# A change to a kernel

A Trainium2 kernel in Tile. Each change is traced through the code before it is run; then its result is given, and at the end why.

## The inputs

From the reference program:

~~~python
D_MODEL = 1024
BATCH = 1
SEQ = 256
DEPTH = 2
M_HEADS = 4
M_QK_DIM = 128
M_V_DIM = 256
M_QK_WIDTH = M_HEADS * M_QK_DIM
M_V_WIDTH = M_HEADS * M_V_DIM
M_CHUNK = 64
CONV_K = 4
A_Q_HEADS = 16
A_KV_HEADS = 4
A_HEAD_DIM = 64
A_GROUP = A_Q_HEADS // A_KV_HEADS
A_Q_WIDTH = A_Q_HEADS * A_HEAD_DIM
A_KV_WIDTH = A_KV_HEADS * A_HEAD_DIM
WINDOW = 128
N_BUCKETS = 32
MAX_DISTANCE = 128
D_FF = 4 * D_MODEL
EPS = 1e-6
IN_SIZES = (2 * M_QK_WIDTH, M_V_WIDTH, M_V_WIDTH, M_HEADS, M_HEADS,
            A_Q_WIDTH, A_KV_WIDTH, A_KV_WIDTH, D_MODEL, D_MODEL)
N_IN = sum(IN_SIZES)
kernel_name = "hybrid_mlstm_swa_sink_t5bias_sqrelu"
_drawn_inputs = setup_inputs
def setup_inputs(seed: int = 0) -> dict:
    key = jax.random.key(seed)
    ks = jax.random.split(key, 20)
    f32 = jnp.float32
    nrm = lambda k, shape, s: jax.random.normal(k, shape, f32) * s
    return {
        "x": nrm(ks[0], (BATCH, SEQ, D_MODEL), 1.0),
        "norm_mix_g": 1.0 + nrm(ks[1], (DEPTH, D_MODEL), 0.05),
        "w_in": nrm(ks[2], (DEPTH, D_MODEL, N_IN), D_MODEL ** -0.5),
        "conv_w": nrm(ks[3], (DEPTH, CONV_K, 2 * M_QK_WIDTH), CONV_K ** -0.5),
        "conv_b": nrm(ks[4], (DEPTH, 2 * M_QK_WIDTH), 0.02),
        "b_igate": nrm(ks[5], (DEPTH, M_HEADS), 0.1),
        "b_fgate": jnp.linspace(3.0, 6.0, M_HEADS, dtype=f32)[None] + nrm(ks[6], (DEPTH, M_HEADS), 0.1),
        "mlstm_norm_g": 1.0 + nrm(ks[7], (DEPTH, M_V_WIDTH), 0.05),
        "attn_sinks": nrm(ks[8], (DEPTH, A_Q_HEADS), 0.5),
        "rel_bias": nrm(ks[9], (N_BUCKETS, A_Q_HEADS), 0.5),
        "w_branch_m": nrm(ks[10], (DEPTH, M_V_WIDTH, D_MODEL), M_V_WIDTH ** -0.5),
        "w_branch_a": nrm(ks[11], (DEPTH, A_Q_WIDTH, D_MODEL), A_Q_WIDTH ** -0.5),
        "w_out": nrm(ks[12], (DEPTH, D_MODEL, D_MODEL), D_MODEL ** -0.5),
        "norm_mlp_g": 1.0 + nrm(ks[13], (DEPTH, D_MODEL), 0.05),
        "w_up": nrm(ks[14], (DEPTH, D_MODEL, D_FF), D_MODEL ** -0.5),
        "w_down": nrm(ks[15], (DEPTH, D_FF, D_MODEL), D_FF ** -0.5),
        "final_norm_g": 1.0 + nrm(ks[16], (D_MODEL,), 0.05),
    }
def setup_inputs(seed=0):
    import zlib
    import numpy as np
    out = dict(_drawn_inputs(seed))
    spreads = {}
    factors = {'conv_b': 8.0, 'b_igate': 64.0, 'mlstm_norm_g': 2.995, 'attn_sinks': 6.683}
    for name, (base, spread) in spreads.items():
        noise = np.random.default_rng([zlib.crc32(name.encode()), seed]).standard_normal(out[name].shape)
        drawn = base * np.exp(spread * noise) if base else spread * noise
        out[name] = __import__('jax').numpy.asarray(drawn.astype(out[name].dtype))
    for name, factor in factors.items():
        out[name] = (out[name] * factor).astype(out[name].dtype)
    return out
~~~

## The kernel

This version passes the check below.

~~~python
import math
from contextlib import ExitStack
import numpy as np
import concourse.bass as bass
import concourse.tile as tile
from concourse import mybir
from concourse._compat import with_exitstack
from concourse.masks import make_identity
F32 = mybir.dt.float32
F32R = mybir.dt.float32r
BF16 = mybir.dt.bfloat16
AF = mybir.ActivationFunctionType
ALU = mybir.AluOpType
P = 128
T = 256
D = 1024
KT = D // P
DEPTH = 2
EPS = 1e-6
N_IN = 6664
MV0, MO0, GATE0, AQ0, AK0, GA0, GB0 = 1024, 2048, 3072, 3080, 4104, 4616, 5640
NEG = -1.0e30
NB_BUCKETS = 32
MAXD = 128
D_FF = 4096
def t5_bucket(n):
    max_exact = NB_BUCKETS // 2
    n = np.maximum(n, 0)
    large = max_exact + (
        np.log(np.maximum(n, 1) / max_exact) / np.log(MAXD / max_exact) * (NB_BUCKETS - max_exact)
    ).astype(np.int32)
    large = np.minimum(large, NB_BUCKETS - 1)
    return np.where(n < max_exact, n, large).astype(np.int32)
@with_exitstack
def trunk(ctx: ExitStack, tc: tile.TileContext, x, norm_mix_g, w_in, conv_w, conv_b, b_igate, b_fgate,
          mlstm_norm_g, attn_sinks, rel_bias, w_branch_m, w_branch_a, w_out, norm_mlp_g, w_up, w_down,
          final_norm_g, out):
    nc = tc.nc
    const = ctx.enter_context(tc.tile_pool(name="const", bufs=1))
    wp = ctx.enter_context(tc.tile_pool(name="wp", bufs=1))
    act = ctx.enter_context(tc.tile_pool(name="act", bufs=1))
    ps = ctx.enter_context(tc.tile_pool(name="ps", bufs=1, space=bass.MemoryType.PSUM))
    dram = ctx.enter_context(tc.tile_pool(name="dram", bufs=1, space=bass.MemoryType.DRAM))
    E = mybir.EngineType
    ctx.enter_context(tc.manual_schedule(engines={E.PE, E.Activation, E.DVE, E.SP, E.Pool}))
    n_names = [0]
    def nm(s):
        n_names[0] += 1
        return f"{s}_{n_names[0]}"
    def psA():
        return ps.tile([P, 512], F32, tag="A", bufs=4, name=nm("pa"))
    def psB():
        return ps.tile([P, 512], F32, tag="B", bufs=4, name=nm("pb"))
    def tmp():
        return act.tile([P, 512], F32, tag="tmp", bufs=4, name=nm("tmp"))
    def small():
        return act.tile([P, 8], F32, tag="small", bufs=32, name=nm("sm"))
    def big8(shape=(P, 2, D), dtype=F32):
        return act.tile(list(shape), dtype, tag="big8", bufs=4, name=nm("b8"))
    def xT_tiles(tag):
        if tag == "big8":
            return big8((P, KT, T), F32R), big8((P, KT, T), F32R)
        return (act.tile([P, KT, T], F32R, tag=tag + "h", bufs=1, name=nm("xh")),
                act.tile([P, KT, T], F32R, tag=tag + "l", bufs=1, name=nm("xl")))
    N_RAW, N_SPL, AHEAD = 4, 7, 4
    pieces, pc, last_use, raws = [], {}, {}, {}
    n_dma, n_split = [0], [0]
    def piece(w, kt, c0):
        def load(raw):
            nc.sync.dma_start(raw[:, :1024], w[kt * P : (kt + 1) * P, c0 : c0 + 1024])
        pieces.append((load, 1024))
        return len(pieces) - 1
    def half_piece(w, k2, c0):
        def load(raw):
            nc.sync.dma_start(raw[:, :1024].rearrange("p (k c) -> p k c", k=2),
                              w[k2 * 256 : (k2 + 1) * 256, c0 : c0 + 512].rearrange("(k p) c -> p k c", p=P))
        pieces.append((load, 1024))
        return len(pieces) - 1
    def kv_piece(w, k2):
        def load(raw):
            rv = raw.rearrange("p (k c) -> p k c", k=2)
            wv = w[k2 * 256 : (k2 + 1) * 256, :].rearrange("(k p) c -> p k c", p=P)
            nc.sync.dma_start(rv[:, :, 0:512], wv[:, :, AK0 : AK0 + 512])
            nc.sync.dma_start(rv[:, :, 512:520], wv[:, :, GATE0 : GATE0 + 8])
        pieces.append((load, 1040))
        return len(pieces) - 1
    def pump_dma():
        j = n_dma[0]
        if j < len(pieces):
            raws[j] = wp.tile([P, 1040], F32, tag="raw", bufs=N_RAW, name=nm("raw"))
            pieces[j][0](raws[j])
            n_dma[0] += 1
    los = []
    def pump_lo():
        for j in los:
            raw, n = raws.pop(j), pieces[j][1]
            hi, lo = pc[j]
            nc.vector.tensor_tensor(lo[:, :n], raw[:, :n], hi[:, :n].bitcast(F32), op=ALU.subtract)
            pump_dma()
        los.clear()
    def pump_lo_part(a, b):
        for j in los:
            hi, lo = pc[j]
            nc.vector.tensor_tensor(lo[:, a:b], raws[j][:, a:b], hi[:, a:b].bitcast(F32), op=ALU.subtract)
    def pump_lo_done():
        for j in los:
            raws.pop(j)
            pump_dma()
        los.clear()
    def pump_hi(s, target):
        while n_split[0] <= min(target, len(pieces) - 1):
            j = n_split[0]
            if j >= N_SPL and last_use[j - N_SPL] >= s:
                return
            if j not in raws:
                return
            raw, n = raws[j], pieces[j][1]
            hi = wp.tile([P, 1040], F32R, tag="hi", bufs=N_SPL, name=nm("hi"))
            lo = wp.tile([P, 1040], F32R, tag="lo", bufs=N_SPL, name=nm("lo"))
            nc.scalar.copy(hi[:, :n], raw[:, :n])
            pc[j] = (hi, lo)
            los.append(j)
            n_split[0] += 1
    def pump_split(s, target):
        while True:
            n0 = n_split[0]
            pump_hi(s, target)
            pump_lo()
            if n_split[0] == n0:
                return
    slots = []
    side = {}
    def slot(units, post=()):
        slots.append((units, list(post)))
        i = len(slots) - 1
        for need, _ in units:
            for p_ in need:
                last_use[p_] = i
        return i
    late, limits, tails = {}, {}, {}
    def at(i, f):
        side.setdefault(i, []).append(f)
    last = {}
    def at_last(i, f):
        last.setdefault(i, []).append(f)
    def at_late(i, f):
        late.setdefault(i, []).append(f)
    def run_slots():
        for s, (units, post) in enumerate(slots):
            for f in side.get(s, ()):
                f()
            need = [p_ for n, _ in units for p_ in n]
            target = (max(need) if need else n_split[0] - 1 - AHEAD) + AHEAD
            target = min(target, limits.get(s, target))
            pump_hi(s, target)
            for f in late.get(s, ()):
                f()
            pump_lo()
            pump_split(s, target)
            for f in last.get(s, ()):
                f()
            for _, emit in units:
                emit()
            for f in post:
                f()
    def xs(st, key, xT, pid, kt, tt, hf, first, last, w0=0, n=512):
        def emit():
            xh, xl = st[xT]
            wh, wl = pc[pid]
            b = st[key][:, :n]
            s = slice(tt * P, (tt + 1) * P)
            c = slice(w0 + hf * 512, w0 + hf * 512 + n)
            nc.tensor.matmul(b, xh[:, kt, s], wh[:, c], start=first, stop=False)
            nc.tensor.matmul(b, xh[:, kt, s], wl[:, c], start=False, stop=False)
            nc.tensor.matmul(b, xl[:, kt, s], wh[:, c], start=False, stop=last)
        return ([pid], emit)
    def ws(st, key, half, xT, pid, kt, wc, first, last):
        def emit():
            xh, xl = st[xT]
            wh, wl = pc[pid]
            o = st[key][:, half * T : (half + 1) * T]
            c = slice(wc, wc + P)
            nc.tensor.matmul(o, wh[:, c], xh[:, kt, :], start=first and half == 0, stop=False, skip_group_check=True)
            nc.tensor.matmul(o, wh[:, c], xl[:, kt, :], start=False, stop=False, skip_group_check=True)
            nc.tensor.matmul(o, wl[:, c], xh[:, kt, :], start=False, stop=last, skip_group_check=True)
        return ([pid], emit)
    def call(f):
        return ([], f)
    def xs_group(st, bkey, xT, w, c0, head="k", tail="k", k0=0, first=True, last=True, alloc=True):
        pid = [piece(w, k0 + k, c0) for k in range(8)]
        start = len(slots)
        tails[start] = tail
        def u(k, tt, hf):
            return xs(st, (bkey, tt, hf), xT, pid[k], k, tt, hf, first and k == 0, last and k == 7)
        for g, order in ((0, head), (4, tail)):
            ks = range(g, g + 4)
            if order == "k":
                sl = [[u(k, tt, hf) for tt in (0, 1) for hf in (0, 1)] for k in ks]
            elif order == "t":
                sl = [[u(k, tt, hf) for k in kk for hf in (0, 1)] for tt in (0, 1) for kk in (ks[:2], ks[2:])]
            elif order == "th":
                sl = [[u(k, tt, hf) for k in ks] for tt in (0, 1) for hf in (0, 1)]
            elif order == "ht":
                sl = [[u(k, tt, hf) for k in ks] for hf in (0, 1) for tt in (0, 1)]
            for x_ in sl:
                slot(x_)
        if alloc:
            at(start, lambda: st.update({(bkey, tt, hf): psA() for tt in (0, 1) for hf in (0, 1)}))
        return start
    def ws_slot(st, bkey, xT, w, kt, c0, alloc=psA):
        pid = piece(w, kt, c0)
        i = slot([ws(st, (bkey, m // 2), m % 2, xT, pid, kt, m * P, kt == 0, kt == KT - 1) for m in range(8)])
        if kt == 0:
            at(i, lambda: st.update({(bkey, m): alloc() for m in range(4)}))
        return i
    def ws_group(st, bkey, xT, w, c0, tail="b", head="k"):
        start = len(slots)
        tails[start] = tail
        pid = [piece(w, kt, c0) for kt in range(KT)]
        def u(k, b, hf):
            return ws(st, (bkey, b), hf, xT, pid[k], k, (2 * b + hf) * P, k == 0, k == KT - 1)
        for g, order in ((0, head), (4, tail)):
            ks = range(g, g + 4)
            if order == "k":
                for k in ks:
                    slot([u(k, b, hf) for b in range(4) for hf in range(2)])
            elif order == "p":
                for kk in (ks[:2], ks[2:]):
                    for bb in ((0, 1), (2, 3)):
                        slot([u(k, b, hf) for b in bb for k in kk for hf in range(2)])
            else:
                for b in range(4):
                    slot([u(k, b, hf) for k in ks for hf in range(2)])
        at(start, lambda: st.update({(bkey, b): psA() for b in range(4)}))
        return start
    def after(i, f):
        slots[i][1].append(f)
    def by_bank(s, f):
        for i, (tt, hf) in enumerate(((0, 0), (0, 1), (1, 0), (1, 1))):
            after(s + 4 + i if tails[s] != "k" else s + 7, lambda tt=tt, hf=hf: f(tt, hf))
    def by_ws_bank(s, f):
        for b in range(4):
            after(s + 4 + b if tails[s] != "k" else s + 7, lambda b=b: f(b))
    def evac_split(pt, hi, lo, scale=None):
        if scale is None:
            nc.scalar.copy(hi, pt)
            nc.vector.tensor_tensor(lo, pt, hi.bitcast(F32), op=ALU.subtract)
        else:
            nc.scalar.activation(hi, pt, AF.Copy, scale=scale)
            nc.vector.scalar_tensor_tensor(lo, pt, scale, hi.bitcast(F32), op0=ALU.mult, op1=ALU.subtract)
    def transpose_half(src, xT, tt, hf, scale=None):
        pt = psB()
        for j in range(4):
            nc.tensor.transpose(pt[:, j * P : (j + 1) * P], src[:, j * P : (j + 1) * P], ident)
        s = (slice(None), slice(4 * hf, 4 * hf + 4), slice(tt * P, (tt + 1) * P))
        evac_split(pt.rearrange("p (k t) -> p k t", k=4), xT[0][s], xT[1][s], scale)
    def hc(hf):
        return slice(hf * 512, (hf + 1) * 512)
    class Norm:
        def __init__(self, tt):
            self.tt = tt
            self.ss = small()
            self.xn = {}
        def square(self, hf, eng="act"):
            j = tmp()
            xs_ = X[:, self.tt, hc(hf)]
            a = self.ss[:, hf : hf + 1]
            if eng == "act":
                nc.scalar.activation(j, xs_, AF.Square, scale=1.0 / 32, accum_out=a)
            else:
                nc.vector.tensor_tensor_reduce(j, xs_, xs_, 1.0 / D, 0.0, op0=ALU.mult, op1=ALU.add, accum_out=a)
        def rstd(self):
            ms, self.r = small(), small()
            nc.vector.tensor_scalar(ms[:, :1], self.ss[:, 0:1], EPS, self.ss[:, 1:2], op0=ALU.add, op1=ALU.add)
            nc.gpsimd.tensor_tensor(self.r[:, :1], ms[:, :1], mhalf[:, :1], op=ALU.pow)
        def scale(self, hf, g):
            self.xn[hf] = tmp()
            nc.vector.scalar_tensor_tensor(self.xn[hf], X[:, self.tt, hc(hf)], self.r[:, :1], g(hf), op0=ALU.mult,
                                           op1=ALU.mult)
        def tr(self, hf, xT):
            transpose_half(self.xn[hf], xT, self.tt, hf)
    X = const.tile([P, 2, D], F32, name="X")
    xv = x[0].rearrange("(t p) d -> p t d", p=P)
    gtiles = {}
    def load_g(key, src):
        t = act.tile([P, D], F32, tag="g", bufs=1, name=nm("g"))
        nc.gpsimd.dma_start(t, src.partition_broadcast(P))
        gtiles[key] = t
    def g_of(key):
        return lambda hf: gtiles[key][:, hc(hf)]
    ident = const.tile([P, P], F32, name="ident")
    identb = const.tile([P, P], BF16, name="identb")
    mhalf = const.tile([P, 1], F32, name="mhalf")
    ones = const.tile([P, 1], F32, name="ones")
    mask = const.tile([P, P], BF16, name="mask")
    sel = const.tile([P, 4], F32R, name="sel")
    Rs = const.tile([P, 384], F32R, name="Rs")
    cw = const.tile([P, 80], F32, name="cw")
    gb_bias = const.tile([P, 2, 8], F32, name="gb_bias")
    sink = const.tile([P, 2, 16], F32, name="sink")
    nsink = const.tile([P, 2, 16], F32, name="nsink")
    biasT = const.tile([P, 16, T], F32, name="biasT")
    vm = const.tile([P, 2, 4, 257], F32, name="vm")
    S0 = {}
    N_WARM = (26, 16, 8)
    def small_loads():
        S0["b8"] = big8()
        rows = S0["rows"] = S0["b8"][:80, 0, 0:P]
        rb = S0["rb"] = const.tile([NB_BUCKETS, 16], F32, name="rb")
        nc.sync.dma_start(rb, rel_bias)
        for l in range(DEPTH):
            nc.sync.dma_start(gb_bias[:, l, 0:4], b_igate[l].partition_broadcast(P))
            nc.sync.dma_start(gb_bias[:, l, 4:8], b_fgate[l].partition_broadcast(P))
            nc.sync.dma_start(sink[:, l, :], attn_sinks[l].partition_broadcast(P))
            nc.sync.dma_start(rows[40 * l : 40 * l + 32, :], conv_w[l].rearrange("j (m c) -> (j m) c", c=P))
            nc.sync.dma_start(rows[40 * l + 32 : 40 * l + 40, :], conv_b[l].rearrange("(m c) -> m c", c=P))
    def setup_start():
        grow = big8()[:8, 0, 0:P]
        nc.sync.dma_start(X[:, 0, 0:512], xv[:, 0, 0:512])
        nc.sync.dma_start(X[:, 0, 512:], xv[:, 0, 512:])
        nc.sync.dma_start(grow, norm_mix_g[0].rearrange("(k c) -> k c", c=P))
        for i in range(N_RAW):
            if i == 3:
                nc.sync.dma_start(X[:, 1, :], xv[:, 1, :])
            pump_dma()
        small_loads()
        nc.vector.memset(mhalf, -0.5)
        nc.vector.memset(ones, 1.0)
        j = small()
        nc.scalar.activation(j[:, 0:1], mhalf, AF.Exp)
        make_identity(nc, ident)
        nc.vector.memset(mask, 0.0)
        pw = psA()
        for _ in range(N_WARM[0]):
            nc.tensor.matmul(pw[:, :P], mask, mask, start=True, stop=True)
        pg = psA()
        nc.tensor.transpose(pg[:, :8], grow, ident[:8, :8])
        S0["gcol"] = const.tile([P, KT], F32, name="gcol")
        S0["pg"], S0["pw"] = pg, pw
        for _ in range(N_WARM[1]):
            nc.tensor.matmul(pw[:, :P], mask, mask, start=True, stop=True)
    def setup_small():
        nc.vector.tensor_copy(identb, ident)
        nc.gpsimd.affine_select(
            out=mask, in_=mask, pattern=[[1, P]], compare_op=ALU.is_ge, fill=NEG, base=0, channel_multiplier=-1)
        nc.gpsimd.memset(vm[:, :, :, 256:257], 1.0)
        z = tmp()
        nc.gpsimd.memset(z, 0.0)
        nc.scalar.copy(Rs, z[:, 0:384])
        for r in (0, 32):
            nc.gpsimd.affine_select(out=z[r : r + 32, 0:4], in_=z[r : r + 32, 0:4], pattern=[[-1, 4]],
                                    compare_op=ALU.not_equal, fill=1.0, base=0, channel_multiplier=1)
        nc.scalar.copy(sel, z[:, 0:4])
    def setup_cols():
        pt = psB()
        nc.tensor.transpose(pt[:, :80], S0["rows"], ident[:80, :80])
        nc.vector.tensor_copy(cw, pt[:, :80])
        pt = psB()
        nc.tensor.transpose(pt[:16, :NB_BUCKETS], S0["rb"], ident[:NB_BUCKETS, :NB_BUCKETS])
        nc.vector.tensor_scalar(nsink, sink, -1.0, None, op0=ALU.mult)
        rbT = const.tile([16, NB_BUCKETS], F32, name="rbT")
        nc.vector.tensor_scalar(rbT, pt[:16, :NB_BUCKETS], -1.0, None, op0=ALU.mult)
        Et = S0["b8"][:16, 1, 0:384]
        nc.gpsimd.memset(Et, -NEG)
        bk = t5_bucket(np.arange(P))
        nc.gpsimd.tensor_copy(Et[:, 127 : 127 + 16], rbT[:, 0:16])
        for b in range(16, NB_BUCKETS):
            idx = np.nonzero(bk == b)[0]
            if len(idx):
                lo, n = int(idx[0]), len(idx)
                nc.gpsimd.tensor_copy(Et[:, 127 + lo : 127 + lo + n], rbT[:, b : b + 1].to_broadcast([16, n]))
        ed = dram.tile([16, 384], F32, name="ed")
        nc.gpsimd.dma_start(ed, Et)
        S0["ed"], S0["tz"] = ed, [big8((P, 8, T)) for _ in range(2)]
    def load_bias(q):
        ed, tz = S0["ed"], S0["tz"][q // 2][:, q % 2 * 4 : q % 2 * 4 + 4, :]
        nc.sync.dma_start(tz, bass.AP(ed.tensor, ed.offset + q * 4 * 384, [[1, P], [384, 4], [1, T]]))
    def setup_bias(q):
        tz = S0["tz"][q // 2]
        rev = bass.AP(tz.tensor, tz.offset + (q % 2) * 4 * T + T - 1, [list(tz.ap[0]), [T, 4], [-1, T]])
        nc.scalar.copy(biasT[:, 4 * q : 4 * q + 4, :], rev)
    def boundary(st_prev, bkey, prev, st, xkey, nxt, gkey, xtag):
        def add(tt, hf):
            nc.vector.tensor_tensor(X[:, tt, hc(hf)], X[:, tt, hc(hf)], st_prev[(bkey, tt, hf)], op=ALU.add)
        N = {}
        def s0():
            N[0] = Norm(0)
            add(0, 0)
            N[0].square(0)
        def s1():
            add(0, 1)
            N[0].square(1)
            N[0].rstd()
            N[0].scale(0, g_of(gkey))
            N[0].scale(1, g_of(gkey))
        def s2():
            N[1] = Norm(1)
            add(1, 0)
        after(prev, s0)
        after(prev + 1, s1)
        after(prev + 2, s2)
        def mid(hf):
            if hf == 0:
                st[xkey] = xT_tiles(xtag)
            N[0].tr(hf, st[xkey])
        slots[prev + 3][0].insert(2, call(lambda: mid(0)))
        slots[prev + 3][0].insert(4, call(lambda: mid(1)))
        k3 = slots[nxt + 1][0][-1][0][0]
        def s3():
            add(1, 1)
            N[1].square(0)
            pump_hi(nxt, k3)
            N[1].square(1)
            pump_lo_part(0, 512)
            N[1].rstd()
            pump_lo_part(512, 1024)
            pump_lo_done()
            N[1].scale(0, g_of(gkey))
            N[1].scale(1, g_of(gkey))
        after(prev + 3, s3)
        limits[nxt] = limits[nxt + 1] = k3
        slots[nxt + 1][0].insert(2, call(lambda: N[1].tr(0, st[xkey])))
        slots[nxt + 1][0].insert(4, call(lambda: N[1].tr(1, st[xkey])))
    def first_norm(st, xtag, nxt):
        xh, xl = st["hT"] = xT_tiles(xtag)
        N = [Norm(0), Norm(1)]
        gcol, xn, pts = S0["gcol"], {}, {}
        def scale(tt, hf):
            xn[tt, hf] = tmp()
            nc.vector.tensor_scalar(xn[tt, hf], X[:, tt, hc(hf)], N[tt].r[:, :1], None, op0=ALU.mult)
        def tr(tt, hf):
            pts[tt, hf] = psB()
            for j in range(4):
                nc.tensor.transpose(pts[tt, hf][:, j * P : (j + 1) * P], xn[tt, hf][:, j * P : (j + 1) * P], ident)
        def hi(tt, ks):
            for k in ks:
                nc.scalar.activation(xh[:, k, tt * P : (tt + 1) * P], pts[tt, k // 4][:, k % 4 * P : (k % 4 + 1) * P],
                                     AF.Copy, scale=gcol[:, k : k + 1])
        def lo(tt, ks):
            for k in ks:
                s = slice(tt * P, (tt + 1) * P)
                nc.vector.scalar_tensor_tensor(xl[:, k, s], pts[tt, k // 4][:, k % 4 * P : (k % 4 + 1) * P],
                                               gcol[:, k : k + 1], xh[:, k, s].bitcast(F32), op0=ALU.mult,
                                               op1=ALU.subtract)
        N[0].square(0)
        N[0].square(1, "dve")
        N[0].rstd()
        nc.scalar.copy(gcol, S0["pg"][:, :8])
        pump_hi(0, 0)
        scale(0, 0)
        tr(0, 0)
        for _ in range(N_WARM[2]):
            nc.tensor.matmul(S0["pw"][:, :P], mask, mask, start=True, stop=True)
        pump_lo_part(0, 512)
        hi(0, (0, 1))
        lo(0, (0, 1))
        pump_lo_part(512, 1024)
        pump_lo_done()
        pump_hi(0, 1)
        hi(0, (2, 3))
        pump_lo()
        lo(0, (2, 3))
        pump_hi(0, 2)
        N[1].square(0)
        N[1].square(1)
        pump_lo()
        N[1].rstd()
        scale(0, 1)
        pump_hi(0, 3)
        scale(1, 0)
        pump_lo()
        scale(1, 1)
        def tr_all(tt, hf):
            tr(tt, hf)
            hi(tt, range(4 * hf, 4 * hf + 4))
            lo(tt, range(4 * hf, 4 * hf + 4))
        for i in range(4):
            limits[nxt + i] = 3 + max(0, i - 1)
        slots[nxt + 1][0].insert(2, call(lambda: tr_all(1, 0)))
        slots[nxt + 2][0].insert(1, call(lambda: tr_all(0, 1)))
        slots[nxt + 2][0].insert(4, call(lambda: tr_all(1, 1)))
    def mixer(l, ta, tb):
        w = w_in[l]
        st = {}
        s_mv = xs_group(st, "mv", "hT", w, MV0, head="t")
        def mv_evac(tt, hf):
            o = vm[:, tt, 2 * hf : 2 * hf + 2, 0:256]
            i = st[("mv", tt, hf)].rearrange("p (h c) -> p h c", h=2)
            if hf:
                nc.vector.tensor_copy(o, i)
            else:
                nc.scalar.copy(o, i)
        by_bank(s_mv, mv_evac)
        s_kv = len(slots)
        for k2 in range(4):
            pid = kv_piece(w, k2)
            units = []
            for kk in range(2):
                kt, w0 = 2 * k2 + kk, kk * 520
                f, e = kt == 0, kt == 7
                units += [ws(st, "kk", m, "hT", pid, kt, w0 + m * P, f, e) for m in range(2)]
                units += [xs(st, ("kv", tt), "hT", pid, kt, tt, 0, f, e, w0=w0 + 256, n=264) for tt in range(2)]
            slot(units)
        at(s_kv, lambda: st.update({("kv", 0): psA(), ("kv", 1): psA(), "kk": psA()}))
        def kv_evac():
            va = st["va"] = act.tile([P, 2, 256], F32, tag="va", bufs=1, name=nm("va"))
            gt = st["gt"] = act.tile([P, 2, 8], F32, tag="gt", bufs=1, name=nm("gt"))
            st["kraw"] = tmp()
            nc.scalar.copy(st["kraw"], st["kk"])
            for tt in range(2):
                nc.vector.tensor_tensor(gt[:, tt, :], st[("kv", tt)][:, 256:264], gb_bias[:, l, :], op=ALU.add)
                nc.vector.tensor_copy(va[:, tt, :], st[("kv", tt)][:, 0:256])
        after(s_kv + 3, kv_evac)
        def k_split():
            kh = st["kh"] = act.tile([P, 4, T], F32R, tag="kh", bufs=1, name=nm("kh"))
            kl = st["kl"] = act.tile([P, 4, T], F32R, tag="kl", bufs=1, name=nm("kl"))
            kr = st["kraw"].rearrange("p (a t) -> p a t", a=2)
            for par in range(2):
                src = kr[par * 64 : par * 64 + 64]
                own, oth = slice(par * 64, par * 64 + 64), slice(64 - par * 64, 128 - par * 64)
                khv, klv = (t[:, 2 * par : 2 * par + 2, :] for t in (kh, kl))
                for d in (own, oth):
                    nc.scalar.copy(khv[d], src)
                    nc.gpsimd.tensor_tensor(klv[d], src, khv[own].bitcast(F32), op=ALU.subtract)
        s_aq = ws_group(st, "aq", "hT", w, AQ0)
        def aq_evac(i):
            if i % 2 == 0:
                st[("q", i // 2)] = big8((P, 8, T), F32R)
            t = st[("q", i // 2)].rearrange("p (b a) t -> p b a t", b=2)
            bi = st[("aq", i)].rearrange("p (m t) -> p m t", m=2)
            h0 = 2 * (i % 2)
            for par in range(2):
                r = slice(par * 64, par * 64 + 64)
                nc.scalar.activation(t[r, par, h0 : h0 + 2, :], bi[r], AF.Copy, scale=-0.125)
            for par in range(2):
                r, o = slice(par * 64, par * 64 + 64), slice(64 - par * 64, 128 - par * 64)
                nc.vector.scalar_tensor_tensor(t[o, par, h0 : h0 + 2, :], bi[r], -0.125,
                                               t[r, par, h0 : h0 + 2, :].bitcast(F32), op0=ALU.mult,
                                               op1=ALU.subtract)
        for i in range(4):
            after(s_aq + (4 + i if tails[s_aq] != "k" else 7), lambda i=i: aq_evac(i))
        at(s_aq + 1, k_split)
        def s24():
            return act.tile([P, 2, 4], F32, tag="small", bufs=32, name=nm("sm"))
        def gates1():
            gt = st["gt"]
            f = gt[:, :, 4:8]
            e, z, z2, q, mn, a1, a2, a3 = (s24() for _ in range(8))
            g = nc.gpsimd
            nc.vector.scalar_tensor_tensor(a1, f, -1.0, f, op0=ALU.mult, op1=ALU.min)
            nc.scalar.activation(e, a1, AF.Exp)
            nc.vector.tensor_scalar(mn, f, 0.0, None, op0=ALU.min)
            g.tensor_scalar(a2, e, 2.0, None, op0=ALU.add)
            nc.vector.reciprocal(a3, a2)
            g.tensor_tensor(z, e, a3, op=ALU.mult)
            g.tensor_tensor(z2, z, z, op=ALU.mult)
            g.tensor_scalar(q, z2, 1.0 / 15, 1.0 / 13, op0=ALU.mult, op1=ALU.add)
            for k in (11, 9, 7, 5, 3, 1):
                qm, qn = s24(), s24()
                g.tensor_tensor(qm, q, z2, op=ALU.mult)
                g.tensor_scalar(qn, qm, 1.0 / k, None, op0=ALU.add)
                q = qn
            qm, qn = s24(), s24()
            g.tensor_tensor(qm, q, z, op=ALU.mult)
            g.tensor_scalar(qn, qm, -2.0, None, op0=ALU.mult)
            lf = st["lf"] = act.tile([P, 2, 4], F32, tag="lf", bufs=1, name=nm("lf"))
            g.tensor_tensor(lf, qn, mn, op=ALU.add)
        def gates2():
            pg = psB()
            for tt in range(2):
                nc.tensor.transpose(pg[:4, tt * P : (tt + 1) * P], st["lf"][:, tt, :], ident)
                nc.tensor.transpose(pg[:4, T + tt * P : T + (tt + 1) * P], st["gt"][:, tt, 0:4], ident)
            G = big8((P, 4, 512))
            LT, R = G[:4, 0, :], G[:4, 3, 0:384]
            nc.vector.tensor_copy(LT, pg[:4, :])
            B, A, M, NMr = G[:4, 1, 0:T], G[:4, 1, T:], G[:4, 2, 0:T], G[:4, 2, T:]
            st["gv"] = (R, B, A, M, NMr)
            for tt in range(2):
                s = slice(tt * P, (tt + 1) * P)
                nc.vector.tensor_tensor_scan(B[:, s], ones[:4, :].to_broadcast([4, P]), LT[:, s], 0.0, op0=ALU.mult, op1=ALU.add)
            nc.vector.tensor_tensor(A, LT[:, T:], B, op=ALU.subtract)
        def gates2b():
            R, B, A, M, NMr = st["gv"]
            m1 = act.tile([4, 1], F32, tag="m1", bufs=1, name=nm("m1"))
            nc.vector.tensor_tensor_scan(M[:, 0:P], A[:, 0:P], A[:, 0:P], 0.0, op0=ALU.max, op1=ALU.max)
            nc.vector.tensor_tensor(m1, B[:, P - 1 : P], M[:, P - 1 : P], op=ALU.add)
            nc.vector.tensor_tensor_scan(M[:, P:T], A[:, P:T], A[:, P:T], m1, op0=ALU.max, op1=ALU.max)
        def gates2c():
            R, B, A, M, NMr = st["gv"]
            nc.vector.tensor_scalar(R[:, 0:P], M[:, 0:P], -1.0, None, op0=ALU.mult)
            nc.vector.tensor_scalar(R[:, P : 2 * P], M[:, P:T], -1.0, B[:, P - 1 : P], op0=ALU.mult, op1=ALU.add)
            nc.vector.tensor_scalar(R[:, 2 * P :], M[:, P:T], -1.0, None, op0=ALU.mult)
            nc.vector.scalar_tensor_tensor(NMr, B, -1.0, M, op0=ALU.mult, op1=ALU.subtract)
            nc.scalar.copy(Rs[0:4, :], R)
            nc.vector.tensor_tensor(Rs[32:36, :], R, Rs[0:4, :].bitcast(F32), op=ALU.subtract)
            st["A"], st["NMr"] = A, NMr
        def gates3():
            pc_ = psB()
            for tt in range(2):
                s = slice(tt * P, (tt + 1) * P)
                nc.tensor.transpose(pc_[:, tt * 8 : tt * 8 + 4], st["A"][:, s], ident[:4, :4])
                nc.tensor.transpose(pc_[:, tt * 8 + 4 : tt * 8 + 8], st["NMr"][:, s], ident[:4, :4])
            cols = st["cols"] = act.tile([P, 2, 8], F32, tag="cols", bufs=1, name=nm("cols"))
            guard = st["guard"] = act.tile([P, 2, 4], F32, tag="guard", bufs=1, name=nm("guard"))
            pcv = pc_[:, :16].rearrange("p (t c) -> p t c", t=2)
            nc.vector.tensor_copy(cols, pcv)
            nc.scalar.activation(guard, pcv[:, :, 4:8], AF.Exp)
        at_late(s_aq + 1, gates1)
        at_last(s_aq + 8, gates2)
        at_last(s_aq + 9, gates2b)
        at_last(s_aq + 10, gates2c)
        at(s_aq + 14, gates3)
        s_qk = ws_group(st, "qk", "hT", w, 0, tail="k", head="p")
        def cwc(j, m):
            return cw[:, 40 * l + j * 8 + m : 40 * l + j * 8 + m + 1]
        def qk_evac(i):
            if i == 0:
                st["raw"] = big8((P, 8, T))
                st["qkT"] = big8((P, 8, T))
            b = st[("qk", i)].rearrange("p (m t) -> p m t", m=2)
            o = st["raw"][:, 2 * i : 2 * i + 2, :]
            if i % 2:
                nc.vector.tensor_copy(o, b)
            else:
                nc.scalar.copy(o, b)
        for i in range(4):
            after(s_qk + (4 + i if tails[s_qk] != "k" else 7), lambda i=i: qk_evac(i))
        def conv(m):
            raw, y = st["raw"], st["qkT"]
            for s in (1, 2, 3):
                nc.vector.scalar_tensor_tensor(y[:, m, s:], raw[:, m, : T - s], cwc(3 - s, m), y[:, m, s:],
                                               op0=ALU.mult, op1=ALU.add)
        def conv0(m):
            raw, y = st["raw"], st["qkT"]
            nc.scalar.activation(y[:, m, :], raw[:, m, :], AF.Identity, bias=cwc(4, m), scale=cwc(3, m))
        def silu(i):
            y = st["qkT"][:, 2 * i : 2 * i + 2, :]
            th = tmp().rearrange("p (m t) -> p m t", m=2)
            nc.scalar.activation(th, y, AF.Tanh, scale=0.5)
            nc.vector.scalar_tensor_tensor(y, th, 1.0, y, op0=ALU.add, op1=ALU.mult)
        s_mo = xs_group(st, "mo", "hT", w, MO0, tail="th")
        for m in range(8):
            at_last(s_mo + 2 * m, lambda m=m: conv0(m))
            at_late(s_mo + 2 * m + 1, lambda m=m: conv(m))
        s_gb = None
        def mo_evac(tt, hf):
            if (tt, hf) == (0, 0):
                st["mo_t"] = big8()
            nc.scalar.activation(st["mo_t"][:, tt, hc(hf)], st[("mo", tt, hf)], AF.Tanh, scale=0.5)
        by_bank(s_mo, mo_evac)
        def mo_g(tt, hf):
            o = st["mo_t"][:, tt, hc(hf)]
            nc.vector.scalar_tensor_tensor(o, o, 1.0, gtiles["gm"][:, hc(hf)], op0=ALU.add, op1=ALU.mult)
        def gate(key, c0):
            s = ws_group(st, key, "hT", w, c0, tail="k")
            def evac(b):
                if b == 0:
                    st[key + "_t"] = big8((P, 4, 512))
                nc.scalar.activation(st[key + "_t"][:, b, :], st[(key, b)], AF.Tanh, scale=0.5)
            by_ws_bank(s, evac)
            return s
        s_gb = gate("gb", GB0)
        s_ga = gate("ga", GA0)
        for i in range(4):
            at_late(s_mo + 4 * i + 6, lambda i=i: silu(i))
            at_last(s_gb + i, lambda i=i: mo_g(i // 2, i % 2))
        s_ba = ws_group(st, "ba", "haT", w_branch_a[l], 0)
        def ba_evac(b):
            if b == 0:
                st["y"] = big8((P, 4, 512))
            nc.vector.scalar_tensor_tensor(st["y"][:, b, :], st["gb_t"][:, b, :], 1.0, st[("ba", b)],
                                           op0=ALU.add, op1=ALU.mult)
        by_ws_bank(s_ba, ba_evac)
        def att1(h):
            g = h // 4
            q, kh, kl = st[("q", h // 8)][:, h % 2 * 4 + h % 8 // 2, :], st["kh"], st["kl"]
            gk = g % 2 * 2 + g // 2
            sp = psB()
            nc.tensor.matmul(sp[:, 0:P], q[:, 0:P], kh[:, gk, 0:P], start=True, stop=False, skip_group_check=True)
            nc.tensor.matmul(sp[:, 0:P], q[:, 0:P], kl[:, gk, 0:P], start=False, stop=True, skip_group_check=True)
            nc.tensor.matmul(sp[:, P : 3 * P], q[:, P:T], kh[:, gk, :], start=False, stop=False, skip_group_check=True)
            nc.tensor.matmul(sp[:, P : 3 * P], q[:, P:T], kl[:, gk, :], start=False, stop=True, skip_group_check=True)
            L = act.tile([P, 384], F32, tag="L", bufs=4, name=nm("L"))
            nmx, sm = small(), small()
            sk, nsk = sink[:, l, h : h + 1], nsink[:, l, h : h + 1]
            nc.vector.tensor_tensor_reduce(L[:, 0:P], sp[:, 0:P], biasT[:, h, P:T], 1.0, nsk, op0=ALU.add,
                                           op1=ALU.min, accum_out=nmx[:, 0:1])
            nc.vector.tensor_tensor_reduce(L[:, P:384], sp[:, P:384], biasT[:, h, :], 1.0, nsk, op0=ALU.add,
                                           op1=ALU.min, accum_out=nmx[:, 1:2])
            nc.scalar.activation(L[:, 0:P], L[:, 0:P], AF.Exp, scale=-1.0, bias=nmx[:, 0:1], accum_out=sm[:, 0:1])
            nc.scalar.activation(L[:, P:384], L[:, P:384], AF.Exp, scale=-1.0, bias=nmx[:, 1:2], accum_out=sm[:, 1:2])
            nc.scalar.activation(sm[:, 2:4], nmx[:, 0:2], AF.Exp, bias=sk)
            st[("att", h)] = (L, sm)
        def att2(h):
            L, sm = st[("att", h)]
            dn = small()
            nc.vector.tensor_tensor(dn[:, 0:2], sm[:, 0:2], sm[:, 2:4], op=ALU.add)
            nc.vector.reciprocal(dn[:, 2:4], dn[:, 0:2])
            nc.gpsimd.tensor_scalar(L[:, 0:P], L[:, 0:P], dn[:, 2:3], None, op0=ALU.mult)
            nc.gpsimd.tensor_scalar(L[:, P:384], L[:, P:384], dn[:, 3:4], None, op0=ALU.mult)
        def att3(h):
            L, _ = st[("att", h)]
            tp = psB()
            for j in range(3):
                nc.tensor.transpose(tp[:, j * P : (j + 1) * P], L[:, j * P : (j + 1) * P], ident)
            PT = act.tile([P, 384], F32, tag="PT", bufs=4, name=nm("PT"))
            if h in (0, 14):
                nc.vector.tensor_copy(PT, tp[:, 0:384])
            else:
                nc.scalar.copy(PT, tp[:, 0:384])
            st[("att", h)] = PT
        def att4(h0):
            g = h0 // 4
            if h0 == 0:
                st["haT"] = xT_tiles(tb)
            st["pv"] = psB()
            pv, va, haT = st["pv"], st["va"], st["haT"]
            vs = slice(g * 64, (g + 1) * 64)
            for h in range(h0, h0 + 4):
                c = slice((h % 4 // 2) * T, (h % 4 // 2 + 1) * T)
                hs = slice((h % 2) * 64, (h % 2) * 64 + 64)
                o, PT = pv[hs, c], st[("att", h)]
                nc.tensor.matmul(o, va[:, 0, vs], PT[:, 0:T], start=(h < h0 + 2), stop=False, skip_group_check=True)
                nc.tensor.matmul(o[:, P:T], va[:, 1, vs], PT[:, T:384], start=False, stop=True, skip_group_check=True)
            evac_split(pv.rearrange("p (m t) -> p m t", m=2), haT[0][:, 2 * g : 2 * g + 2, :],
                       haT[1][:, 2 * g : 2 * g + 2, :])
        heads_at = (2, 3, 3, 4, 5, 6, 6, 7, 8, 9, 10, 12, 14, 20, 20, 22)
        for h in range(16):
            at_late(s_qk + heads_at[h], lambda h=h: att1(h))
        steps = [(heads_at[h] + j, 4 - j, f, h) for h in range(16) for j, f in ((1, att2), (3, att3))]
        steps += [(heads_at[h + 3] + 4, 0, att4, h) for h in range(0, 16, 4)]
        for i, _, f, h in sorted(steps, key=lambda t: (t[0], t[1], t[3])):
            at(s_qk + i, lambda f=f, h=h: f(h))
        sc = 0.25 * 128.0 ** -0.5
        def mem1(h):
            cols, qk = st["cols"], st["qkT"]
            pw = psB()
            nc.tensor.matmul(pw[:, :384], sel[:, h : h + 1].to_broadcast([P, P]), Rs, start=True, stop=False,
                             skip_group_check=True)
            nc.tensor.matmul(pw[:, 0:P], identb, mask, start=False, stop=False, skip_group_check=True)
            nc.tensor.matmul(pw[:, T:384], identb, mask, start=False, stop=True, skip_group_check=True)
            W = act.tile([P, 384], F32, tag="L", bufs=4, name=nm("W"))
            nc.scalar.activation(W[:, 0:T], pw[:, 0:T], AF.Exp, bias=cols[:, 0, h : h + 1])
            nc.scalar.activation(W[:, T:384], pw[:, T:384], AF.Exp, bias=cols[:, 1, h : h + 1])
            sp = psB()
            nc.tensor.matmul(sp[:, 0:T], qk[:, 4 + h, 0:P], qk[:, h, :], start=True, stop=True,
                             skip_group_check=True)
            nc.tensor.matmul(sp[:, T:384], qk[:, 4 + h, P:T], qk[:, h, P:T], start=False, stop=True,
                             skip_group_check=True)
            nc.vector.scalar_tensor_tensor(W, sp[:, :384], sc, W, op0=ALU.mult, op1=ALU.mult)
            st[("W", h)] = W
        def mem2(h):
            W, guard, mo = st[("W", h)], st["guard"], st["mo_t"]
            pns = []
            for tt in range(2):
                pn = psB()
                nc.tensor.matmul(pn[:, :257], W[:, tt * P : (tt + 1) * P], vm[:, 0, h, :], start=True, stop=(tt == 0))
                if tt:
                    nc.tensor.matmul(pn[:, :257], W[:, T:384], vm[:, 1, h, :], start=False, stop=True)
                pns.append(pn)
            rr, s2, rs = small(), small(), small()
            for tt in range(2):
                pn, dd = pns[tt], small()
                nc.vector.tensor_scalar(dd[:, 1:2], pn[:, 256:257], -1.0, guard[:, tt, h : h + 1], op0=ALU.mult,
                                        op1=ALU.max)
                nc.vector.tensor_scalar(dd[:, 0:1], pn[:, 256:257], dd[:, 1:2], None, op0=ALU.max)
                nc.vector.reciprocal(rr[:, tt : tt + 1], dd[:, 0:1])
                j = tmp()
                nc.scalar.activation(j[:, :256], pn[:, :256], AF.Square, scale=rr[:, tt : tt + 1],
                                     accum_out=s2[:, tt : tt + 1])
            nc.vector.tensor_scalar(s2[:, 2:4], s2[:, 0:2], 4.0 / 256, 4.0 * EPS, op0=ALU.mult, op1=ALU.add)
            nc.gpsimd.tensor_tensor(rs[:, 0:2], s2[:, 2:4], mhalf.to_broadcast([P, 2]), op=ALU.pow)
            st[("mem", h)] = (pns, rr, rs)
        def mem3(h):
            pns, rr, rs = st[("mem", h)]
            mo = st["mo_t"]
            nc.vector.tensor_tensor(rs[:, 2:4], rs[:, 0:2], rr[:, 0:2], op=ALU.mult)
            for tt in range(2):
                o = mo[:, tt, h * 256 : (h + 1) * 256]
                nc.vector.scalar_tensor_tensor(o, pns[tt][:, :256], rs[:, 2 + tt : 3 + tt], o, op0=ALU.mult,
                                               op1=ALU.mult)
        for h in range(4):
            at(s_ga + 2 * h + 1, lambda h=h: mem1(h))
            at_late(s_ga + 2 * h + 2, lambda h=h: mem2(h))
            at(s_ga + 2 * h + 4, lambda h=h: mem3(h))
        def hm_tr(tt, hf):
            if (tt, hf) == (0, 0):
                st["hmT"] = xT_tiles(ta)
            transpose_half(st["mo_t"][:, tt, hc(hf)], st["hmT"], tt, hf)
        for i in range(4):
            at(s_ba + (1, 3, 4, 5)[i], lambda i=i: hm_tr(i // 2, i % 2))
        s_bm = ws_group(st, "bm", "hmT", w_branch_m[l], 0)
        def y_part(b):
            if b == 0:
                st["yT"] = xT_tiles(tb)
            t, yy = tmp(), st["y"][:, b, :]
            nc.vector.scalar_tensor_tensor(t, st["ga_t"][:, b, :], 1.0, st[("bm", b)], op0=ALU.add, op1=ALU.mult)
            nc.vector.tensor_tensor(yy, yy, t, op=ALU.add)
            evac_split(yy.rearrange("p (m t) -> p m t", m=2), st["yT"][0][:, 2 * b : 2 * b + 2, :],
                       st["yT"][1][:, 2 * b : 2 * b + 2, :], scale=0.5)
        by_ws_bank(s_bm, y_part)
        s_wo = xs_group(st, "wo", "yT", w_out[l], 0, tail="th")
        at(s_kv, lambda: load_g("gm", mlstm_norm_g[l]))
        at_late(s_ga + 3, lambda: load_g("mlp", norm_mlp_g[l]))
        return st, s_mv, s_wo
    def mlp(l, ta, tb):
        st = {}
        NCH = D_FF // D
        s_u0 = len(slots)
        pid = [half_piece(w_up[l], k2, 0) for k2 in range(4)]
        for tt in range(2):
            for kk in (0, 2):
                slot([xs(st, ("u0", tt), "h2", pid[k2], 2 * k2 + j, tt, j, k2 + j == 0, k2 + j == 4)
                      for k2 in (kk, kk + 1) for j in range(2)])
        pid = [half_piece(w_up[l], k2, 512) for k2 in range(4)]
        for k2 in range(4):
            slot([ws(st, ("u0b", b // 2), b % 2, "h2", pid[k2], 2 * k2 + j, j * 512 + b * P, k2 + j == 0, k2 + j == 4)
                  for j in range(2) for b in range(4)])
        at(s_u0, lambda: st.update({("u0", 0): psA(), ("u0", 1): psA(), ("u0b", 0): psA(), ("u0b", 1): psA()}))
        us = {}
        def relu_sq(src):
            r = tmp()
            nc.scalar.activation(r, src, AF.Relu)
            nc.vector.scalar_tensor_tensor(r, src, 0.0, r, op0=ALU.max, op1=ALU.mult)
            return r
        def u0_tok(tt):
            st[("u0s", tt)] = relu_sq(st[("u0", tt)])
        def u0_ch():
            sq = [relu_sq(st[("u0b", b)]) for b in range(2)]
            for b in range(2):
                s = (slice(None), slice(4 + 2 * b, 6 + 2 * b), slice(None))
                evac_split(sq[b].rearrange("p (m t) -> p m t", m=2), *(x_[s] for x_ in st[("u", 0)]))
        def u0_tr(tt):
            if tt == 0:
                st[("u", 0)] = xT_tiles(tb)
            transpose_half(st[("u0s", tt)], st[("u", 0)], tt, 0)
        def u_evac(c):
            u = st[("u", c)] = xT_tiles(tb if c % 2 == 0 else "big8")
            sq = [relu_sq(st[(f"u{c}", i)]) for i in range(4)]
            for i in range(4):
                sv = sq[i].rearrange("p (m t) -> p m t", m=2)
                evac_split(sv, u[0][:, 2 * i : 2 * i + 2, :], u[1][:, 2 * i : 2 * i + 2, :])
        def U(j):
            c, kt = 1 + j // 8, j % 8
            i = ws_slot(st, f"u{c}", "h2", w_up[l], kt, c * D, alloc=psB)
            if kt == 7:
                after(i, lambda: u_evac(c))
            return i
        def Dn(j):
            c, kt = j // 8, j % 8
            pid = piece(w_down[l], j, 0)
            ends = l + 1 == DEPTH and j == 27
            return slot([xs(st, ("d", tt, hf), ("u", c), pid, kt, tt, hf, j == 0, ends and tt == 1 and hf == 1)
                         for tt in (0, 1) for hf in (0, 1)])
        for tt in range(2):
            after(s_u0 + 1 + 2 * tt, lambda tt=tt: u0_tok(tt))
            at_late(s_u0 + 5 + tt, lambda tt=tt: u0_tr(tt))
        after(s_u0 + 7, u0_ch)
        for j in range(4):
            U(j)
        for j in range(28):
            i = Dn(j)
            if j == 0:
                at(i, lambda: st.update({("d", tt, hf): psA() for tt in (0, 1) for hf in (0, 1)}))
            if j < 20:
                U(4 + j)
        pid = [piece(w_down[l], 28 + k, 0) for k in range(4)]
        s_t = len(slots)
        for tt in (0, 1):
            for hf in (0, 1):
                if l + 1 == DEPTH and tt and hf:
                    at(len(slots), lambda: st.update({("e", e): psB() for e in range(2)}))
                    for e in range(2):
                        slot([xs(st, ("e", e), ("u", 3), pid[k], 4 + k, tt, hf, k == 0, k == 3, w0=256 * e, n=256)
                              for k in range(4)])
                else:
                    slot([xs(st, ("d", tt, hf), ("u", 3), pid[k], 4 + k, tt, hf, False, k == 3) for k in range(4)])
        if l + 1 < DEPTH:
            at(s_t - 12, lambda: load_g("mix", norm_mix_g[l + 1]))
        else:
            at(s_t - 12, lambda: load_g("fin", final_norm_g))
        return st, s_u0, s_t
    prev = None
    firsts = []
    for l in range(DEPTH):
        ta, tb = "xa", "xb"
        stm, s_mv, s_wo = mixer(l, ta, tb)
        if prev is None:
            firsts = (stm, ta, s_mv)
        else:
            boundary(prev[0], "d", prev[1], stm, "hT", s_mv, "mix", ta)
        stp, s_u0, s_t = mlp(l, ta, tb)
        boundary(stm, "wo", s_wo + 4, stp, "h2", s_u0, "mlp", ta)
        prev = (stp, s_t)
        if l == 0:
            at(s_mv + 2, setup_small)
            at(s_mv + 4, setup_cols)
            for q in range(4):
                at(s_mv + 12 + q, lambda q=q: load_bias(q))
                at(s_mv + 18 + q, lambda q=q: setup_bias(q))
    stp, s_t = prev
    ov = out[0].rearrange("(t p) d -> p t d", p=P)
    def fin0(hf):
        xx = X[:, 0, hc(hf)]
        nc.vector.tensor_tensor(xx, xx, stp[("d", 0, hf)], op=ALU.add)
        if hf == 0:
            S0["fn"] = Norm(0)
        n = S0["fn"]
        n.square(hf)
        if hf:
            for h2 in (0, 1):
                xx = X[:, 0, hc(h2)]
                nc.vector.tensor_tensor(xx, xx, gtiles["fin"][:, hc(h2)], op=ALU.mult)
                if h2 == 0:
                    n.rstd()
            o = tmp()
            nc.scalar.activation(o, X[:, 0, hc(0)], AF.Copy, scale=n.r[:, :1])
            nc.scalar.dma_start(ov[:, 0, hc(0)], o)
            o = tmp()
            nc.vector.tensor_scalar(o, X[:, 0, hc(1)], n.r[:, :1], None, op0=ALU.mult)
            nc.sync.dma_start(ov[:, 0, hc(1)], o)
    def fin1(part):
        a, b = ((0, 512), (512, 768), (768, 1024))[part]
        xx, d = X[:, 1, a:b], stp[("e", part - 1) if part else ("d", 1, 0)]
        if part == 0:
            S0["ss"] = small()
            nc.vector.tensor_tensor(X[:, 1, 512:], X[:, 1, 512:], stp[("d", 1, 1)], op=ALU.add)
        ss = S0["ss"]
        nc.vector.tensor_tensor(xx, xx, d[:, : b - a], op=ALU.add)
        j = tmp()
        nc.scalar.activation(j[:, : b - a], xx, AF.Square, scale=1.0 / 32, accum_out=ss[:, part : part + 1])
        if part == 1:
            nc.vector.tensor_scalar(ss[:, 3:4], ss[:, 0:1], EPS, ss[:, 1:2], op0=ALU.add, op1=ALU.add)
        if part < 2:
            nc.vector.tensor_tensor(xx, xx, gtiles["fin"][:, a:b], op=ALU.mult)
            return
        ms, r = small(), small()
        nc.vector.tensor_tensor(ms[:, :1], ss[:, 2:3], ss[:, 3:4], op=ALU.add)
        nc.gpsimd.tensor_tensor(r[:, :1], ms[:, :1], mhalf[:, :1], op=ALU.pow)
        o = tmp()
        nc.scalar.activation(o[:, :384], X[:, 1, 0:384], AF.Copy, scale=r[:, :1])
        nc.scalar.dma_start(ov[:, 1, 0:384], o[:, :384])
        o = big8()[:, 0, :]
        nc.vector.scalar_tensor_tensor(o[:, 768:1024], xx, r[:, :1], gtiles["fin"][:, a:b], op0=ALU.mult, op1=ALU.mult)
        nc.vector.tensor_scalar(o[:, 384:768], X[:, 1, 384:768], r[:, :1], None, op0=ALU.mult)
        nc.sync.dma_start(ov[:, 1, 384:1024], o[:, 384:1024])
    for hf in range(2):
        after(s_t + hf, lambda hf=hf: fin0(hf))
    for part in range(3):
        after(s_t + 2 + part, lambda part=part: fin1(part))
    setup_start()
    first_norm(*firsts)
    run_slots()
_INS = ["x", "norm_mix_g", "w_in", "conv_w", "conv_b", "b_igate", "b_fgate", "mlstm_norm_g", "attn_sinks",
        "rel_bias", "w_branch_m", "w_branch_a", "w_out", "norm_mlp_g", "w_up", "w_down", "final_norm_g"]
def kernel(**inputs):
    import concourse.bacc as bacc
    from concourse.bass_utils import run_bass_kernel_spmd
    nc = bacc.Bacc("TRN2", target_bir_lowering=False, num_devices=1)
    arrays, args = {}, []
    for name in _INS:
        a = np.ascontiguousarray(inputs[name])
        arrays[f"in_{name}"] = a
        args.append(nc.dram_tensor(f"in_{name}", a.shape, mybir.dt.from_np(a.dtype), kind="ExternalInput").ap())
    args.append(nc.dram_tensor("out_0", (1, T, D), F32, kind="ExternalOutput").ap())
    with tile.TileContext(nc) as tc:
        trunk(tc, *args)
    r = run_bass_kernel_spmd(nc, [arrays], core_ids=[0])
    return r.results[0]["out_0"]
~~~

## The check

Each version is built for the chip and then run in the instruction-level simulator with its race detector on. The run must end, and the outputs must be finite and agree with the reference within bounds. A version can fail by a data race, a semaphore race, a deadlock, NaN or inf, wrong values, a read of memory that it has not written, or a refusal by the build. The simulator fills memory that was never written with NaN and refuses most reads of bytes that still belong to an earlier tile. Tile gives a tile its slot at its first write; tiles of one tag take their slots in the order in which the code first writes them, while other ready work may be reordered; a deadlock over slots is found when the kernel is built. The race detector takes semaphore waits and drains, with what follows from them, as order. Queue order serves between TensorE's matmuls and transposes, except in the row-tile case below; on another engine it does not order a compute instruction's write after an earlier compute instruction's read, whatever the distance. It also counts as data races, when nothing orders them, two engines on one PSUM bank and 32-partition quadrant, reads included; two matmuls from different row tiles of one tiling mode into one bank and quadrant; and two Pool instructions in which different Q7 cores both read or both write the same 16 partitions, the cores being counted from each operand's start partition. A wait on an engine's compute instruction covers its earlier compute instructions. Most reads of SBUF or PSUM bytes last written under another tensor's name are refused, padding included.

## Change 1, to the kernel above

~~~diff
--- before.py
+++ after.py
@@ -539,7 +539,6 @@
                                                op1=ALU.subtract)
         for i in range(4):
             after(s_aq + (4 + i if tails[s_aq] != "k" else 7), lambda i=i: aq_evac(i))
-        at(s_aq + 1, k_split)
         def s24():
             return act.tile([P, 2, 4], F32, tag="small", bufs=32, name=nm("sm"))
         def gates1():
@@ -606,10 +605,11 @@
             nc.vector.tensor_copy(cols, pcv)
             nc.scalar.activation(guard, pcv[:, :, 4:8], AF.Exp)
         at_late(s_aq + 1, gates1)
-        at_last(s_aq + 8, gates2)
-        at_last(s_aq + 9, gates2b)
-        at_last(s_aq + 10, gates2c)
-        at(s_aq + 14, gates3)
+        at_late(s_aq + 1, k_split)
+        at_last(s_aq + 6, gates2)
+        at_last(s_aq + 7, gates2b)
+        at_last(s_aq + 8, gates2c)
+        at(s_aq + 10, gates3)
         s_qk = ws_group(st, "qk", "hT", w, 0, tail="k", head="p")
         def cwc(j, m):
             return cw[:, 40 * l + j * 8 + m : 40 * l + j * 8 + m + 1]
@@ -724,7 +724,7 @@
                 nc.tensor.matmul(o[:, P:T], va[:, 1, vs], PT[:, T:384], start=False, stop=True, skip_group_check=True)
             evac_split(pv.rearrange("p (m t) -> p m t", m=2), haT[0][:, 2 * g : 2 * g + 2, :],
                        haT[1][:, 2 * g : 2 * g + 2, :])
-        heads_at = (2, 3, 3, 4, 5, 6, 6, 7, 8, 9, 10, 12, 14, 20, 20, 22)
+        heads_at = (0, 1, 2, 3, 4, 5, 6, 7, 8, 9, 10, 12, 14, 20, 20, 22)
         for h in range(16):
             at_late(s_qk + heads_at[h], lambda h=h: att1(h))
         steps = [(heads_at[h] + j, 4 - j, f, h) for h in range(16) for j, f in ((1, att2), (3, att3))]
@@ -896,8 +896,8 @@
             at(s_mv + 2, setup_small)
             at(s_mv + 4, setup_cols)
             for q in range(4):
-                at(s_mv + 12 + q, lambda q=q: load_bias(q))
-                at(s_mv + 18 + q, lambda q=q: setup_bias(q))
+                at(s_mv + 10 + q, lambda q=q: load_bias(q))
+                at(s_mv + 16 + q, lambda q=q: setup_bias(q))
     stp, s_t = prev
     ov = out[0].rearrange("(t p) d -> p t d", p=P)
     def fin0(hf):
~~~

### Trace

**1. Hunks.**
- Hunk 1 removes `at(s_aq + 1, k_split)`.
- Hunk 2 re-adds `k_split` as `at_late(s_aq + 1, ...)` behind gates1. It moves gates2, gates2b and gates2c from slots s_aq+8, 9, 10 to +6, 7, 8, and gates3 from +14 to +10. Touched: tags kh, kl, tmp, lf, gt, big8 (G), B, m1, cols, guard; tensor Rs.
- Hunk 3 changes the first eight entries of `heads_at` from 2,3,3,4,5,6,6,7 to 0..7. Touched: tags B, L, PT, small, xb.
- Hunk 4 moves `load_bias` from s_mv+12+q to +10+q and `setup_bias` from +18+q to +16+q. Touched: tz (big8), ed, biasT.

**2. Slot numbers, layer 0.** Each eight-slot group gives mv 0–7, kv 8–11, aq 12–19, qk 20–27, mo 28–35, gb 36–43, ga 44–51, ba 52–59. `run_slots` emits side, pump_hi, late, pump_lo and pump_split, last, units, post. New places:
- load_bias in side 10–13;
- gates1 then k_split in late 13;
- setup_bias in side 16–19;
- gates2, 2b, 2c in last 18, 19, 20;
- gates3 in side 22;
- att1(0..7) in late 20–27.

**3. k_split.** It reads `st["kraw"]`, a tmp tile written by `nc.scalar.copy(st["kraw"], st["kk"])` in post 11. Is kraw still held in late 13? Slots 12 and 13 take no other tmp, and a tile is kept until its last accessor. kh and kl have one buffer each. In layer 1 the earlier tiles were last read by layer 0's att1(15) in late 42, far before. The first reader of the new kh is att1(0) in late 20. Closed.

**4. k_split behind gates1 on the engines.** gates1 interleaves DVE `a1`, ACT `e`, Pool `a2`, DVE `a3`, then a Pool chain ending in `lf`. k_split then adds ACT copies into khv and Pool subtracts into klv. Can a cycle form? The ACT copies wait only for kraw and the kh slot. The Pool subtracts wait for those copies. Nothing in gates1 reads kh or kl, so every wait points backwards in emission order. pump_hi's ACT copies come earlier in the slot and the matching lo subtracts later on DVE; neither is read by k_split. No cycle.

**5. Pool cores.** Operands starting at partition 64 put cores 0–3 on partitions 64–127, while the gates1 operands there use cores 4–7. Does the swap bring shared bytes? gates1 touches small tiles, gt's derivatives and lf. k_split touches kraw, kh and kl. The four klv writes cover kl[0:64, 0:2], kl[64:128, 0:2], kl[64:128, 2:4] and kl[0:64, 2:4], which are disjoint, and the two reads of each src have the same start. The Trainium skill's warning on consecutive Pool instructions concerns one reading what another core just wrote. No klv subtract reads a Pool result, since kraw and khv come from ACT. A reading that ignored addresses would leave some risk in either order; no byte is shared.

**6. big8, four buffers, layer 0.** First-write order was grow, b8, tz0, tz1, q0, q1, G, raw, qkT. Now gates2 (last 18) comes before the post of slot 18, where aq_evac(2) first writes q1, so G precedes q1. Can the pool run dry?
- tz0 at side 10 and tz1 at side 12: grow and b8 hold the other two places.
- q0 in post 16: grow was last read in setup (`pg` transpose), so it is free.
- G in last 18: b8's last accessors are the `rows` transpose and the DMA `ed <- Et` of slot 4, so it is free.
- q1 in post 18: tz0 was last read by setup_bias(1) in side 17, so it is free.
- raw in post 27: tz1 was last read by setup_bias(3) in side 19.
- qkT in post 27: G was last read by gates3 in side 22; q0 too is finished after att1(7) in late 27.

Every wait is on an instruction emitted earlier. From mo_t (post 32) on, q0's place is available, raw frees after conv, and q1 after att1(15) in late 42, which did not move. In layer 1 there is no tz, and the big8 tiles of u1 and u3 were read before the boundary. Closed.

**7. Bias path.** load_bias(0) in side 10 reads ed, written on the Pool queue from slot 4's `nc.gpsimd.dma_start(ed, Et)`. The distance fell by two slots; what orders it is Tile's tracked dependency on the DRAM tile, not distance. The SP queue may stall there, holding later weight loads, but slot 4's work needs only small loads issued before slot 0. setup_bias(0..3) in side 16–19 each follow their load by six slots. biasT head 0 is first read in late 20, and heads 4q..4q+3 are all written by side 19.

**8. q before att1.** att1(0) in late 20 uses q0 index 0, att1(1) index 4, written by aq_evac(0) in post 16. Heads 4–7 use h0=2 from aq_evac(1), post 17. q1 is complete in post 19, before head 8 in late 28. va, sink and nsink are older. No read precedes its writer in emission.

**9. L and PT, four buffers each.** For heads 0–10, att1(h) takes L in late 20+h; att3(h) is the last reader of L, in side 23+h. In late 23, L of heads 0–3: att3(0) ran in side 23, so at most three are live. Middle trip: late 27 has 5, 6, 7 live. PT: att4(0) is at heads_at[3]+4 = 7, side 27; att3(4) is also at 4+3 = 7. The sort key gives att4 0 and att3 1, so att4 reads PT0–3 before PT4 is written. For att4(4): 7+4 = 11, and att3(8) is 8+3 = 11, same order. Last: att4(8) at 16 before att3(12) at 17; att4(12) at 26. No slot wait points forward.

**10. haT.** `xT_tiles(tb)` is first written in side 27 rather than 28. In layer 0 tag xb is unused before; in layer 1 its previous tile u(2) ended with Dn 23. Fine.

**11. Gates.** gates2 in last 18 needs lf from late 13. 2b, 2c and gates3 keep their order: 18, 19, 20, 22. Rs was initialised in slot 2, and in layer 1 its previous reads were layer 0's mem1. gates3 reads A and NMr while G is held. cols and guard are rewritten in layer 1 only after layer 0's mem2. Operands are unchanged, so no new engine rule applies.

**12. PSUM tag B.** Each of pg, pc_, sp, tp and pv is evacuated inside its own function. Only mem2's pair is held on, from s_ga+2, where nothing moved. Two live tiles never share a bank, and Tile orders reuse.

**13. Weighing.** No step produced a fault. The riskiest new access is G's first write before q1; it closes with `nc.gpsimd.dma_start(ed, Et)` as the last use of b8. Next is att1(0) in late 20, served by setup_bias(0) in side 16. The remaining doubt is the Pool core rule of step 5. The version is expected to pass.

Verdict before the run: it passes the check (chance of passing: 88 in 100).

### Result

The version passed the check. It also gave the right result on a Trainium2 chip.

## Why change 1 passed

A near version deadlocked:

~~~text
DeadlockException: Deadlock detected!
Tile raw_163_974 (needed by I-975, InstDMACopy from kernel.py::70) is waiting for a slot of tag 'raw' of pool 'wp' (bufs=4); all of that tag's slots are held by raw_134_772, raw_141_808, raw_142_811, raw_143_814.
Tile b8_147_908 (needed by I-909, InstActivation from kernel.py::534) is waiting for a slot of tag 'big8' of pool 'act' (bufs=4); all of that tag's slots are held by b8_144_840, b8_146_879, b8_55_389, b8_56_390.
Tile pa_151_948 (needed by I-1031, InstMatmult from kernel.py::183) is waiting for a slot of tag 'A' of pool 'ps' (bufs=4); all of that tag's slots are held by pa_149_946, pa_150_947, pa_96_616, pa_97_617.
[cut]
~~~

From that version to this one:

~~~diff
--- before.py
+++ after.py
@@ -897,6 +897,6 @@
             at(s_mv + 4, setup_cols)
             for q in range(4):
-                at(s_mv + 12 + q, lambda q=q: load_bias(q))
-                at(s_mv + 18 + q, lambda q=q: setup_bias(q))
+                at(s_mv + 10 + q, lambda q=q: load_bias(q))
+                at(s_mv + 16 + q, lambda q=q: setup_bias(q))
     stp, s_t = prev
     ov = out[0].rearrange("(t p) d -> p t d", p=P)
~~~

The tight place is tag `big8`, four buffers. In layer 0, `at_last(s_aq + 6, gates2)` gives G its first write in last 18, ahead of q1 in post 18. After grow, b8, tz0, tz1 and q0, G takes the place b8 left, so q1 must take tz0's. tz0 frees only once setup_bias(1) has read it, since `tz = S0["tz"][q // 2]` maps q = 0 and 1 to tz0.

Here `at(s_mv + 16 + q, ...)` puts that read in side 17, before q1. The near version had `s_mv + 18 + q`: side 19, behind q1's first activation on the same scalar queue. Its message shows this: b8_147_908, needed by InstActivation I-909, waits while b8_55_389 and b8_56_390 (likely tz0 and tz1), b8_144_840 (likely q0) and b8_146_879 (likely G) hold the slots. The raw and A waits likely follow from it.

The original kernel kept setup_bias at 18 + q safely, because gates2 stood in last 20: q1 took b8's place, and G took tz0's after side 19. The deciding rule, slots granted in the order of first writes, comes from the check's text and is borne out by the message.

The trace in hindsight. The forecast was right. Step 6 decided it: "tz0 was last read by setup_bias(1) in side 17", one slot before q1.

Step 6 is false in "qkT in post 27": only the tile() call is there; the first write is conv0(0) in last 28, which is later and harmless. Step 12 is false in "Only mem2's pair is held on": `alloc=psB` also holds four banks across each U group, and first_norm's `pts` and the two `e` tiles are held too; none moved. Step 3 is false in "The first reader of the new kh is att1(0)": the Pool subtracts inside k_split read `khv[own]` before that, after the ACT copy that writes it, which is harmless. Step 13 credits b8's last use, which serves G; the tighter wait is q1 on tz0, closed by the moved setup_bias.

The result settles step 5's doubt about Pool cores for the detector; the chip run gave right values.

To carry over. When an allocation is moved ahead of another of the same tag, replay the first writes in order and find which tile each later one must now displace. Check that the displaced tile's last read is emitted before that first write, above all when both sit on one engine's queue.
